# A change to a kernel

A Trainium2 kernel in Tile for eight cores. Each change is traced through the code before it is run; then its result is given, and at the end why.

## The inputs

From the reference program:

~~~python
D_MODEL = 1024
BATCH = 1
SEQ = 128
DEPTH = 2
DEC_BATCH = 1
DEC_SEQ = 512
PAST_LEN = 128
GRID_W = 64
HEAD_DIM = 64
N_HEADS = 8
N_KV_HEADS = 2
GROUP = N_HEADS // N_KV_HEADS
ATTN_W = N_HEADS * HEAD_DIM
KV_W = N_KV_HEADS * HEAD_DIM
WINDOW = 128
BLOCK = 128
HY_W = 512
FILT_EMB = 33
FILT_BANDS = (FILT_EMB - 1) // 2
FILT_HIDDEN = 64
D_FF = 2816
CONV_W = 3
ROPE_BASE = 10000.0
LN_EPS = 1e-5
DEEPNORM_ALPHA = (2 * DEPTH) ** 0.25
DEEPNORM_BETA = (8 * DEPTH) ** -0.25
IN_COLS = ATTN_W + 2 * KV_W + 3 * HY_W + 2 * D_MODEL
SPLITS = [ATTN_W, ATTN_W + KV_W, ATTN_W + 2 * KV_W, ATTN_W + 2 * KV_W + 3 * HY_W,
          ATTN_W + 2 * KV_W + 3 * HY_W + D_MODEL]
kernel_name = 'hybrid_dit_swa_hyena_deepnorm_step'
~~~

The reference program's inputs, by name, type and shape, before any split over the cores:

~~~text
x_prompt: bfloat16 [1, 128, 1024]
x_sample: bfloat16 [1, 512, 1024]
cache_k: bfloat16 [1, 2, 128, 2, 64]
cache_v: bfloat16 [1, 2, 128, 2, 64]
c: bfloat16 [1, 1024]
c_ctx: bfloat16 [1024]
w_ada: bfloat16 [2, 1024, 6144]
b_ada: bfloat16 [2, 6144]
w_in: bfloat16 [2, 1024, 4352]
attn_sink: bfloat16 [2, 8]
hy_conv_w: bfloat16 [2, 3, 1536]
hy_conv_b: bfloat16 [2, 1536]
filt_w1: bfloat16 [2, 33, 64]
filt_b1: bfloat16 [2, 64]
filt_freq1: bfloat16 [2, 64]
filt_w2: bfloat16 [2, 64, 64]
filt_b2: bfloat16 [2, 64]
filt_freq2: bfloat16 [2, 64]
filt_w3: bfloat16 [2, 64, 1024]
hy_bias: bfloat16 [2, 512]
w_pa: bfloat16 [2, 512, 1024]
w_pb: bfloat16 [2, 512, 1024]
w_out: bfloat16 [2, 1024, 1024]
ln1_g: bfloat16 [2, 1024]
ln1_b: bfloat16 [2, 1024]
w_up: bfloat16 [2, 1024, 5632]
ffn_conv_w: bfloat16 [2, 3, 2816]
ffn_conv_b: bfloat16 [2, 2816]
w_down: bfloat16 [2, 2816, 1024]
ln2_g: bfloat16 [2, 1024]
ln2_b: bfloat16 [2, 1024]
~~~

## The kernel

This version passes the check below. Parts that the changes do not touch are left out, as marked.

~~~python
import math
import numpy as np
import concourse.bass as bass
from concourse import mybir
BF = mybir.dt.bfloat16
F32 = mybir.dt.float32
I32 = mybir.dt.int32
AF = mybir.ActivationFunctionType
OP = mybir.AluOpType
AX = mybir.AxisListType
import ml_dtypes
BF_NP = ml_dtypes.bfloat16
# ... lines 13 to 113 left out
def kernel(tc, ins, outs):
# ... lines 115 to 124 left out
    with es:
# ... lines 126 to 552 left out
        def ip_mm(l, ci, j, B):
            c0, c1 = DCH[ci]
            n = c1 - c0
            src = e1[l][ci]
            W = win_t[l]
            ps = psum("mm")
            for k in range(8):
                i = mm_(ps[:, :n], W[:, k, j * 128:(j + 1) * 128], src[:, k, 0:n], start=k == 0, stop=k == 7)
                marks.setdefault(("in", l), i)
                if j == 3:
                    marks.setdefault(("gate", l), i)
            ipp[ci, j] = ps
        def ip_ev(l, ci, j, B):
# ... lines 566 to 617 left out
        def ip(l, ci, j, B):
            ip_mm(l, ci, j, B)
            ip_ev(l, ci, j, B)
# ... lines 621 to 636 left out
        def conv(l, B, c0, c1):
            n = c1 - c0
            t = cwt[l]
            p1 = psum("mm")
            p2 = psum("mm")
            for s0, s1, w in segs(c0, c1):
                a = zc(s0)
                m = s1 - s0
                for r in range(3):
                    mm_(p1[:, s0 - c0:s1 - c0], t[:, r, :], zb1[:, a + r - 1:a + r - 1 + m], start=r == 0, stop=r == 2)
                for r in range(3):
                    mm_(p2[0:64, s0 - c0:s1 - c0], t[0:64, 3 + r, 0:64], zb2[:, a + r - 1:a + r - 1 + m], start=r == 0, stop=r == 2)
            S.activation(B["xx"][:, c0:c1], p1[:, :n], AF.Identity, bias=vcol(3, l))
            V.scalar_tensor_tensor(out=B["uv"][0:64, c0:c1], in0=p2[0:64, :n], scalar=vcol(7, l, 0, 64), in1=B["xx"][0:64, c0:c1],
                                   op0=OP.add, op1=OP.mult)
# ... lines 652 to 720 left out
        def att_soft(l, st):
            nb = len(st)
            sm = P2.tile([128, 6, 4], F32, name="asm", tag="asm", bufs=4)
            for i, (b, ps, w, vs, _) in enumerate(st):
                V.tensor_reduce(out=sm[:, 0, i:i + 1], in_=ps[:, :w], axis=AX.X, op=OP.max)
                V.tensor_scalar(out=sm[:, 1, i:i + 1], in0=sm[:, 0, i:i + 1], scalar1=-0.125, scalar2=sinkf[:, l:l + 1], op0=OP.mult, op1=OP.min)
            for i, (b, ps, w, vs, _) in enumerate(st):
                k = b
                if b < 0:
                    e = P2.tile([128, 384], BF, name="ae", tag="ge")
                else:
                    e = P2.tile([128, 512], BF, name="ae", tag="h") if k == 3 else P1.tile([128, 512], BF, name="ae", tag=f"val{k}")
                S.activation(e[:, :w], ps[:, :w], AF.Exp, scale=0.125, bias=sm[:, 1, i:i + 1], accum_out=sm[:, 2, i:i + 1])
                st[i][4] = e
            S.activation(sm[:, 3, 0:nb], sm[:, 1, 0:nb], AF.Exp, bias=sinkp[:, l:l + 1])
            return sm
# ... lines 737 to 757 left out
        def att_po(l, B, st, pts):
            po = psum("at")
            for i, (b, ps, w, vs, e) in enumerate(st):
                nk = w // 128
                for t in range(nk):
                    x = mm_(po[0:64, i * 128:(i + 1) * 128], vs[t], pts[i][:, t * 128:(t + 1) * 128], start=t == 0, stop=t == nk - 1)
            o = 128 + st[0][0] * 128
            V.tensor_copy(B["ah"][0:64, o:o + len(st) * 128], po[0:64, 0:len(st) * 128])
# ... lines 766 to 835 left out
        def up_mm(l, B, ci, i, which=(0, 1)):
# ... lines 837 to 933 left out
                V.scalar_tensor_tensor(out=fin["yb"][:, s0:s1], in0=ps[:, s0 - c0:s1 - c0], scalar=modv[1][:, 5, w:w + 1],
                                       in1=B["ax2"][:, s0:s1], op0=OP.mult, op1=OP.add)
            S.activation(fin["sq"][:, c0:c1], fin["yb"][:, c0:c1], AF.Square)
            m = len(FT[ci])
            tp = psum("mm", BF, 1024)
            for i, q in enumerate(FT[ci]):
                nc.tensor.transpose(tp[:, i * 128:(i + 1) * 128], fin["yb"][:, q * 128:(q + 1) * 128], ident[:])
            ot = P2.tile([128, 4, 128], BF, name="ot", tag="ot", bufs=1)
            V.tensor_copy(ot[:, 0:m, :], tp[:, :m * 128].rearrange("p (a b) -> p a b", b=128))
            fin["ot"] = ot
        def fin_send(ci):
            gather(fin["eo"][ci], fin["ot"][:, 0:len(FT[ci]), :], "R p i d -> S p i R d")
        def fin_stats(ci):
            m = len(FT[ci])
            ps = psum("at")
            for i, q in enumerate(FT[ci]):
                mm_(ps[:, i:i + 1], fin["yb"][:, q * 128:(q + 1) * 128], onesd[:], start=True, stop=True)
                mm_(ps[:, m + i:m + i + 1], fin["sq"][:, q * 128:(q + 1) * 128], onesd[:], start=True, stop=True)
            st = P2.tile([128, 10], F32, name="st", tag="st")
            S.copy(st[:, 0:2 * m], ps[:, 0:2 * m])
            gather(est[1][ci][:, :, 0:2 * m], st[:, 0:2 * m])
        def fin_apply(ci, sc, i, aff, eng):
            t = fin["t"]
            q = FT[ci][i]
            o = fin["o"][:, q, :]
            y = fin["eo"][ci][:, i].rearrange("p r d -> p (r d)")
            if aff is S:
                S.activation(o, y, AF.Identity, scale=sc[:, 4, i:i + 1], bias=sc[:, 5, i:i + 1])
            else:
                V.tensor_scalar(out=o, in0=y, scalar1=sc[:, 4, i:i + 1], scalar2=sc[:, 5, i:i + 1], op0=OP.mult, op1=OP.add)
            eng.tensor_tensor(out=o, in0=o, in1=t[:, 0, :], op=OP.mult)
            eng.tensor_tensor(out=o, in0=o, in1=t[:, 1, :], op=OP.add)
        def fin_out(q):
            dst = outs[0][0] if q == 0 else outs[1][0, (q - 1) * 128:q * 128, :]
            nc.sync.dma_start(out=dst, in_=fin["o"][:, q, :])
        def bufs_for(l, ax_t):
            B = {}
            B["kq"] = P1.tile([128, 640], BF, name="kq", tag="kq")
            B["q"] = P1.tile([64, 640], BF, name="q", tag="q")
            B["k"] = P1.tile([64, 640], BF, name="k", tag="k")
            B["uv"] = P1.tile([128, 640], BF, name="uv", tag="uv")
            B["uvT"] = P1.tile([128, 5, 128], BF, name="uvT", tag="uvT")
            B["xx"] = P1.tile([128, 640], BF, name="xx", tag="xx")
            B["g"] = P1.tile([128, 2, 640], BF, name="g", tag="g")
            B["ah"] = P1.tile([128, 640], BF, name="ah", tag="ah")
            B["mg"] = P1.tile([128, 640], BF, name="mg", tag="kq")
            B["fo"] = P1.tile([128, 640], BF, name="fo", tag="kq")
            B["h2"] = P2.tile([128, 640], BF, name="h2", tag="h")
            B["hn"] = P2.tile([128, 640], BF, name="hn", tag="h")
            B["u2"] = P1.tile([128, 3, 640], BF, name="u2", tag="u2")
            B["val"] = [P1.tile([128, 640], BF, name=f"val{i}", tag=f"val{i}") for i in range(3)]
            B["yb"] = P1.tile([128, 640], BF, name="yb", tag="uv")
            B["yb2"] = P1.tile([128, 640], BF, name="yb2", tag="xx")
            B["ax"] = ax_t
            B["ax2"] = P2.tile([128, 640], F32, name="ax2", tag="ax")
            if l == 0:
                B["axn"] = P2.tile([128, 640], F32, name="axn", tag="ax")
            return B
        def warm(n):
            ps = psum("at")
            for i in range(n):
                mm_(ps[:], ident[:], cst["dft"][:, 0, 0, :], start=True, stop=True)
        def front3(l, B, h, sp, gl=((0, 3), (0, 4), (1, 3), (1, 4))):
            gi = list(gl)
            gate = []
            def g_mm():
                a = gi.pop(0)
                ip_mm(l, a[0], a[1], B)
                gate.append(a)
            def g_ev():
                while gate:
                    a = gate.pop(0)
                    ip_ev(l, a[0], a[1], B)
            hy_dft(l, B, False)
            hy_dft(l, B, True)
            mp = att_soft(l, sp)
            s01 = att_scores(l, B, [0, 1])
            m01 = att_soft(l, s01)
            s23 = att_scores(l, B, [2, 3])
            dp = att_norm(sp, mp)
# ... lines 1014 to 1035 stand in the diff
            att_po(l, B, s23, p23)
            gather(e2[1], B["ah"][:, 384:640])
            g_ev()
            if "c" in h:
                h["c"]()
            ffn_diags(l)
        def back(l, B, h):
            run = lambda k: h[k]() if k in h else None
            run("o")
            kv_prep(l, B)
            pj = proj(l, B, 0)
            proj_ev(l, B, 0, *pj)
            pj = proj(l, B, 1)
            proj_ev(l, B, 1, *pj)
            run("p")
            corr(l, 1, layer_w[l]["up"], 704)
            run("e")
            out_prep(l, B)
            q0 = out_mm(l, B, 0)
            q1 = out_mm(l, B, 1)
            warm(3)
            ln_stats(B["yb"], [q0, q1], est[0][0])
            out_send(l, B, 1)
            run("a")
            warm(5 if l else 2)
            sc = ln_chain(5, est[0][0])
            table(AF.Gelu)
            up_mm(l, B, 0, 0)
            run("c")
            rw = ln_rows(sc, UCH)
            up_mm(l, B, 0, 1, (0,))
            ln_rows2(rw)
            run("k")
            up_mm(l, B, 0, 1, (1,))
            up_e1(l, B, 0, 0)
            up_mm(l, B, 0, 2, (0,))
            up_e1(l, B, 0, 1)
            up_e2(l, B, 0, 0)
            up_mm(l, B, 0, 2, (1,))
            up_e2(l, B, 0, 1)
            up_e1(l, B, 0, 2)
            up_e3(l, B, 0, 0)
            up_mm(l, B, 1, 0)
            up_e2(l, B, 0, 2)
            run("m")
            up_e3(l, B, 0, 1)
            up_e1(l, B, 1, 0)
            up_mm(l, B, 1, 1)
            up_e3(l, B, 0, 2)
            up_e2(l, B, 1, 0)
            up_e1(l, B, 1, 1)
            up_e3(l, B, 1, 0)
            out_fin(l, B, 0)
            out_fin(l, B, 1)
            up_mm(l, B, 1, 2)
            up_e2(l, B, 1, 1)
            out_fin2(l, B, 0)
            up_e1(l, B, 1, 2)
            up_e3(l, B, 1, 1)
            down(l, B, 0, (0,))
            up_e2(l, B, 1, 2)
            up_e3(l, B, 1, 2)
            out_fin2(l, B, 1)
            table(AF.Exp)
            kv_out(l, B)
            run("n")
            down(l, B, 0, (1, 2))
            if l == 0:
                post_mm(l, B, 0)
            run("d")
            down(l, B, 1, (0,))
            if l:
                fin_mm(B, 0)
                fin_send(0)
            down(l, B, 1, (1,))
            if l:
                fin_stats(0)
            down(l, B, 1, (2,))
        with tc.collective(replica_groups=ALL, sems=24,
                           shared_outs=[t[:] for t in e1[0] + e1[1] + ex + e3 + e4 + eu[0] + [ekv]] + [t[:] for a in est for t in a] + [t[:] for t in eab.values()]) as cc:
            cc_box[0] = cc
            cc_box[1] = list(cc.sems)
            gather(e1[0][0][:, :, 0:383], h_sb[:, 0:383])
            loads_after(hmod)
            load_win_c(0, win_t[0], ((128, pid * 64 + 1280), (192, pid * 64 + 768)))
            load_filt(0)
            load_filt(1)
            load_win_c(0, win_t[0], ((0, kvh * 64 + 512), (64, pid * 64)))
            load_const("win", [128, 5, 128], tabs["win"][bass.ds(pid * 128, 128), :].rearrange("p (a b) -> p a b", b=128), F32)
            load_const("rot", [128, 128], tabs["rot"][:, :])
            load_const("cos", [128, 512], tabs["cos"][:, :])
            load_const("sin", [128, 512], tabs["sin"][:, :])
            load_const("dft", [128, 2, 4, 512], tabs["dft"][:, :, :, :])
            ctx0 = load_ctx(0)
            load_const("dftp", [128, 4, 128], tabs["dftp"][:, :, :])
            load_const("mask", [128, 256], tabs["mask"][:, :])
            load_ada(0, 3)
            load_ada(0, 4)
            load_win_b(0, win_t[0])
            load_const("idft", [128, 2, 4, 512], tabs["idft"][:, :, :, :])
            load_const("sel", [4, 2, 128], tabs["sel"][:, :, :])
            pab0 = load_pab(0)
            load_ada(0, 2)
            up0 = load_up(0)
            vec_filt()
            filt_prep(0)
            filt_prep(1)
            filt_mlp(0, 0)
            filt_mlp(1, 0)
            vec_a()
            B0 = bufs_for(0, ax)
            conv_diags(0)
            gather(e1[0][1][:], h_sb[:, 383:640])
            vectors_b()
            filt_prep2(0)
            filt_prep2(1)
            ip(0, 0, 2, B0)
            ip(0, 0, 1, B0)
            filt_mlp(0, 1)
# ... lines 1155 to 1169 stand in the diff
            def f0c():
                vec_b()
                ada_chunk(0, 3)
                ada_chunk(0, 4)
                ada_chunk(0, 2)
                affine(0, 1, 0, 4, 3)
            def f0p():
                loads_after(marks["proj0"])
                load_up2(0, up0)
                filt_w3(1)
            front3(0, B0, {"c": f0c}, sp0)
            def f0k():
                loads_after(marks["up", 0])
                load_ada(0, 5)
                load_ada(1, 1)
                layer_w[0]["dn"] = load_dn(0)
                load_ada(1, 0)
                win_t[1] = load_win_a(1)
                load_win_r(1, win_t[1])
                load_win_b(1, win_t[1])
                box.append(load_ctx(1))
                load_ada(1, 3)
                load_ada(1, 4)
            def f0a():
                ada_chunk(0, 5)
            def f0m():
                ada_chunk(1, 1)
                ada_chunk(1, 0)
                affine(0, 2, 1, 1, 0)
            def f0l():
                conv_diags(1)
            box = []
            back(0, B0, {"p": f0p, "k": f0a, "m": f0m, "c": f0k, "d": f0l, "a": lambda: filt_dft(1)})
            ctx1 = box[0]
            B1 = bufs_for(1, B0["axn"])
            post_mm(0, B0, 1)
            corr(0, 2, win_t[1], 640, (0,))
            post_st(0, B0)
            post_hn(0, B0, 1)
            late = []
            corr(0, 2, win_t[1], 640, (1,), late)
            sc = ln_chain(5, est[1][0])
            ip_mm(1, 0, 2, B1)
            rw = ln_rows(sc, DCH)
            for o, i_ in late:
                V.tensor_copy(o, i_)
            ip_mm(1, 0, 1, B1)
            ln_rows2(rw)
            loads_after(marks["chain"])
            layer_w[1] = {}
            layer_w[1]["pab"] = load_pab(1)
            load_ada(1, 2)
            layer_w[1]["up"] = load_up(1)
            layer_w[1]["dn"] = load_dn(1)
            ip_ev(1, 0, 2, B1)
            ip_ev(1, 0, 1, B1)
            ip_mm(1, 0, 0, B1)
            ip_mm(1, 1, 2, B1)
            ip_ev(1, 0, 0, B1)
            ip_mm(1, 1, 1, B1)
            conv(1, B1, 0, 382)
            ip_ev(1, 1, 2, B1)
            ip_ev(1, 1, 1, B1)
            ip_mm(1, 1, 0, B1)
            uv_trans(1, B1, 0, 2)
            layer_w[1]["ctx"] = ctx_fin(1, ctx1)
            conv(1, B1, 382, 640)
            ip_ev(1, 1, 0, B1)
            uv_trans(1, B1, 2, 5)
            sp1 = att_scores(1, B1, [-1])
            def f1c():
                ada_chunk(1, 3)
                ada_chunk(1, 4)
                ada_chunk(1, 2)
                affine(1, 1, 1, 4, 3)
            def f1p():
                post_fin(0, B0, 0)
                post_fin(0, B0, 1)
            def f1e():
                post_fin2(0, B0, 0)
                post_fin2(0, B0, 1)
# ... lines 1251 to 1274 left out
~~~

## The check

Each version is built for the chip and then run in the instruction-level simulator with its race detector on. The run must end, and the outputs must be finite and agree with the reference within bounds. A version can fail by a data race, a semaphore race, a deadlock, NaN or inf, wrong values, a read of memory that it has not written, or a refusal by the build. The simulator fills memory that was never written with NaN and refuses most reads of bytes that still belong to an earlier tile. Tile gives a tile its slot at its first write; tiles of one tag take their slots in the order in which the code first writes them, while other ready work may be reordered; a deadlock over slots is found when the kernel is built.

## Change 1, to the kernel above

~~~diff
--- before.py
+++ after.py
@@ -1014,22 +1014,21 @@
             pp = att_pt(sp, dp)
             hy_prod(l, B, False)
             g_mm()
-            m23 = att_soft(l, s23)
             d01 = att_norm(s01, m01)
             p01 = att_pt(s01, d01, True)
             hy_prod(l, B, True)
-            g_mm()
+            g_ev()
+            m23 = att_soft(l, s23)
             att_po(l, B, sp, pp)
+            att_po(l, B, s01, p01)
             hy_idft_mm(l, B, False)
             hy_idft_mm(l, B, True)
-            g_ev()
-            att_po(l, B, s01, p01)
+            g_mm()
             hy_out(l, B, 0, 128)
             hy_out(l, B, 128, 384)
             gather(e2[0][:], B["ah"][:, 0:384])
             hy_out(l, B, 384, 640)
             d23 = att_norm(s23, m23)
-            g_mm()
             p23 = att_pt(s23, d23)
             g_ev()
             g_mm()
@@ -1155,15 +1154,15 @@
             ip(0, 1, 2, B0)
             filt_mlp(1, 1)
             ip(0, 1, 1, B0)
-            ip_mm(0, 0, 0, B0)
             conv(0, B0, 0, 382)
-            ip_mm(0, 1, 0, B0)
+            conv(0, B0, 382, 640)
             filt_w3(0)
             table(AF.Exp)
-            conv(0, B0, 382, 640)
-            ip_ev(0, 0, 0, B0)
+            ip_mm(0, 0, 0, B0)
+            ip_mm(0, 1, 0, B0)
             uv_trans(0, B0, 0, 5)
             layer_w[0] = {"ctx": ctx_fin(0, ctx0), "pab": pab0, "up": up0}
+            ip_ev(0, 0, 0, B0)
             ip_ev(0, 1, 0, B0)
             sp0 = att_scores(0, B0, [-1])
             filt_dft(0)
~~~

### Trace

1. Hunks in order.
 - front3, line 1017: `m23 = att_soft(l, s23)` moves below `p01` and the second `hy_prod`; it touches `asm`, `ae` tiles and the s23 score banks.
 - The second `g_mm()` after `hy_prod(l, B, True)` becomes `g_ev()`.
 - `att_po(l, B, s01, p01)` moves ahead of the two `hy_idft_mm`; it touches a `psum("at")` tile and `B["ah"]` columns 128 to 384.
 - `g_ev()` after the idft matmuls becomes `g_mm()`.
 - `g_mm()` between `d23` and `p23` is removed.
 - Layer 0 prologue: `conv(0, B0, 382, 640)` moves up; both `ip_mm(0, x, 0)` come after `table(AF.Exp)`; `ip_ev(0, 0, 0, B0)` moves below `ctx_fin`. `psum("mm")` tiles are touched.

2. Prologue, inputs of the moved conv. `conv` reads `zb1` and `zb2` and writes `B["xx"]`, `B["uv"]`. The calls `ip(0, 0, 2)`, `ip(0, 0, 1)`, `ip(0, 1, 2)`, `ip(0, 1, 1)` all stand above it, for both chunks. Layer 1 runs `conv(1, B1, 382, 640)` before `ip_ev(1, 1, 0, B1)`, after `ip_ev` of j=2 and j=1, so j=0 is not an input of conv there either. `uv_trans(0, B0, 0, 5)` still follows both conv calls.

3. Prologue, banks. Each conv takes two "mm" tiles; each `ip_mm` takes one, held until its `ip_ev`. Before: one ip tile plus two conv, then two ip tiles plus two conv, a peak of four. After: conv pairs alone, then two ip tiles held across `uv_trans` and `ctx_fin`. Do these need more than the tag has? Their bodies and the psum helper are left out; the printed order holds at most two ip tiles there, against four "mm" tiles in the earlier order. `att_scores(0, B0, [-1])` still follows `ip_ev(0, 0, 0)` and `ip_ev(0, 1, 0)`, so the q and k data are asked for after their evacuation.

4. front3, `m23` moved. `att_soft` writes `sm[:, 0..3]` and the `ae` tiles for blocks 2 and 3: tag `val2`, and tag `h` for k == 3. Its readers are `att_norm(s23, m23)` and `att_pt(s23, d23)`, both later still. `asm` tiles are written in the same order sp, s01, s23, with bufs=4. The s23 score banks now live through `p01`; whether `att_pt` shares their tag is in left-out lines, so nothing is concluded.

5. front3, `att_po` moved. It needs `p01`, made above it. It writes `ah` rows 0 to 63, columns 128:384; `gather(e2[0][:], B["ah"][:, 0:384])` comes after it and after the `hy_out` calls. The read is covered.

6. front3, gate sequence by hand. `gi` has four entries: (0,3), (0,4), (1,3), (1,4). Each `g_mm` pops exactly one; `g_ev` drains only what was popped.
 Before: g_mm (0,3); g_mm (0,4); g_ev both; g_mm (1,3); g_ev; g_mm (1,4); last g_ev.
 After: g_mm (0,3); g_ev; g_mm (0,4) after the idft; g_ev after `p23`, evacuating (0,4); g_mm (1,3); last `g_ev()` evacuates (1,3).

7. Does anything else pop (1,4)? The lines of `front3` before line 1014 hold no `g_mm`, and those after line 1035 hold only `g_ev`. The hunk's 22 old lines contain four `g_mm()`, its 21 new lines three. `front3(0, B0, {"c": f0c}, sp0)` passes no `gl`, so the default four apply. In the prologue layer 0 issues only j = 2, 1, 0; `back` issues no `ip`. Hence ip (1,4) for layer 0 is never computed.

8. Consequence. `B["g"]` is `[128, 2, 640]`, with j=3 and j=4 as the two gates by the marks and the shape. The second plane in chunk 1, roughly columns 383 to 640, gets no write. The first-layer tile sits in tag "g" of P1. The evacuation and `proj_ev` bodies are left out, but a gate computed for each column exists to be used by the projection over both chunks, `proj_ev(l, B, 0, ...)` and `proj_ev(l, B, 1, ...)`. Its slot received no data there in layer 0, so the read returns fill NaN or another tile's bytes.

9. Weighing. The missing gate is certain on every schedule. A slot cycle among the "at" or "mm" tiles is only a possibility resting on unseen code. The forecast is a read of unwritten memory in layer 0's gate multiplication, ahead of any NaN reaching an output.

Verdict before the run: it reads memory that it has not written, or goes out of bounds (chance of passing: 4 in 100).

### Result

The version read memory that it had not written, or went out of bounds.

~~~text
concourse.bass_interp.WorkerFailure: Worker process crashed during simulation: 1 (exit code 1), 2 (exit code 1), 3 (exit code 1), 4 (exit code 1), 6 (exit code 1), 8 (exit code 1)
Worker 1 raised RuntimeError: Attempt to read data for sbuf tensor g_366 (id: 101) accessed memory that's partially uninitialized
(The other workers' errors are in this exception's `raised`, and on stderr.)
~~~

## Trying a fix

Steps 6 to 8 found it: `g_366`, in worker 1's line, is likely `B["g"]`, whose (1, 4) part layer 0 never writes. The repair needs a fourth `g_mm()`; beside the last one, the closing `g_ev()` drains both, and every moved line stays.

~~~diff
--- before.py
+++ after.py
@@ -1033,4 +1033,5 @@
             g_ev()
             g_mm()
+            g_mm()
             att_po(l, B, s23, p23)
             gather(e2[1], B["ah"][:, 384:640])
~~~

Four pops now match the four entries of `gi`, and the final `g_ev()` evacuates (1, 3) and (1, 4). Two "mm" tiles are held across one `att_po`, which takes an "at" tile; the passing kernel also held two gate tiles across an `att_po`. The failing version already built, so its other moves closed no slot cycle. What remains is a race or wrong value that the early stop hid, which seems unlikely. Chance of passing: 88 in 100.

The patched version passed the check.

The run confirms that a fourth `g_mm()` removes the uninitialized read, and that two gate tiles held across the last `att_po` build and pass; the patched version was not run on a chip. It cures the fault and keeps every moved line. No hunk was tested alone. The edit is in `front3` itself, so it covers each call.

## Why change 1 failed

The deciding rule comes from the code: each `g_mm()` pops one entry with `gi.pop(0)`, and `g_ev()` evacuates only what was popped, so the pops must equal the length of `gl`. Before the change the four `g_mm()` calls matched the four default entries, and the closing `g_ev()` drained the last one. The change left three, so (1, 4) was neither computed nor evacuated.

A chip would likely give wrong values too. By the printed code, no call evacuates (1, 4) into the gate, so whatever bytes lay in SBUF would likely enter the layer's result (not run).

The trace in hindsight. The forecast was right. Steps 6 and 7 decided it.

Two details need correcting, and the forecast rests on neither. Step 5 puts the gather after the `hy_out` calls, but `hy_out(l, B, 384, 640)` stands below it, by its arguments on other columns. Step 8 ends with a read that returns NaN or another tile's bytes, but the simulator raised an error at the read. Step 8 rested on the left-out evacuation and `proj_ev` bodies for the plane and the reader; the message settles the tensor's name, not the reading instruction. Steps 3 and 4 left bank use open on unprinted helpers; the patched version keeps those reorderings, so the result settles that together they build and run under this check.

To carry over. When a change reorders calls that pop from a work list, count the pops on the path against the list's length and confirm that each popped entry is evacuated before the first read of the part of the tile that it fills.
